# A change to a kernel

A Trainium2 kernel in raw Bass. Each change is traced through the code before it is run; then its result is given, and at the end why.

## The inputs

From the reference program:

~~~python
D_MODEL = 1024
BATCH = 1
SEQ = 512
DEPTH = 1
HEAD_DIM = 64
N_HEADS_NSA = 8
N_KV_NSA = 2
GROUP_NSA = N_HEADS_NSA // N_KV_NSA
N_HEADS_FOX = 8
MIX_WIDTH = (N_HEADS_NSA + N_HEADS_FOX) * HEAD_DIM
NSA_Q_W = N_HEADS_NSA * HEAD_DIM
NSA_KV_W = N_KV_NSA * HEAD_DIM
FOX_W = N_HEADS_FOX * HEAD_DIM
PROJ_SIZES = (NSA_Q_W, NSA_KV_W, NSA_KV_W, NSA_KV_W, NSA_KV_W, NSA_KV_W, NSA_KV_W,
              3 * N_HEADS_NSA, FOX_W, FOX_W, FOX_W, N_HEADS_FOX)
IN_WIDTH = sum(PROJ_SIZES)
D_FF = 2816
D_PLE = 256
ROPE_THETA = 500000.0
ROT_DIM = HEAD_DIM // 4
CMP_BLOCK = 32
CMP_STRIDE = 16
CMP_HIDDEN = 256
SEL_BLOCK = 64
SEL_TOPK = 16
WINDOW = 512
NSA_Q_BLOCK = 32
FOX_Q_BLOCK = 128
FORCED_SCORE = 1e6
EPS = 1e-6
NEG = -1e30
N_META = 16
HGRN_HEADS = 8
HGRN_EXPAND = 128
HGRN_FDIM = HGRN_HEADS * HGRN_EXPAND
HGRN_VDIM = D_MODEL
HGRN_HEAD_V = HGRN_VDIM // HGRN_HEADS
CONV_DIM = D_MODEL
CONV_WIDTH = 3
FFN_CONV_WIDTH = 3
CHUNK = 64
IN_TOTAL = sum(IN_SIZES)
def setup_inputs(seed=0):
    out = dict(first_inputs(seed))
    for name, value in second_inputs(seed + 1).items():
        if name != "x":
            out[name + "_2"] = value
    return out
def setup_inputs(seed=0):
    import zlib
    import numpy as np
    out = dict(_drawn_inputs(seed))
    spreads = {}
    factors = {'q_norm_nsa': 2.757,
     'k_norm_cmp': 3.819,
     'k_norm_slc': 5.796,
     'k_norm_win': 6.628,
     'cmp_pos_k': 8.0,
     'cmp_pos_v': 3.469,
     'ffn2_norm': 3.491,
     'ple_gate_norm': 6.872,
     'ple_norm': 2.844,
     'lb_param_2': 8.0,
     'attn_norm_w_2': 4.246,
     'hgrn_norm_w_2': 61.747,
     'ffn_norm_w_2': 26.692,
     'ffn_conv_b_2': 40.075,
     'final_norm_w_2': 7.79}
    for name, (base, spread) in spreads.items():
        noise = np.random.default_rng([zlib.crc32(name.encode()), seed]).standard_normal(out[name].shape)
        drawn = base * np.exp(spread * noise) if base else spread * noise
        out[name] = jnp.asarray(drawn.astype(out[name].dtype))
    for name, factor in factors.items():
        out[name] = (out[name] * factor).astype(out[name].dtype)
    return out
~~~

## The kernel

This version passes the check below. Parts that the changes do not touch are left out, as marked.

~~~python
from contextlib import ExitStack
import concourse.bass as bass
from concourse import mybir
F32 = mybir.dt.float32
F32R = mybir.dt.float32r
BF16 = mybir.dt.bfloat16
U8 = mybir.dt.uint8
ACT = mybir.ActivationFunctionType
ALU = mybir.AluOpType
AX_X = mybir.AxisListType.X
P = 128
D = 1024
KD = D // P
S = 512
M = 16
# ... lines 16 to 21 left out
NKV = 2
DP = 256
CB, CS = 32, 16
NC = (S - CB) // CS + 1
CH = 256
# ... lines 27 to 32 left out
VH = 8
HG = VH // 2
# ... lines 35 to 68 left out
        at = 0
# ... lines 70 to 86 left out
NSA_KEYS = [(b, t, g) for g in range(NKV) for b, t in enumerate((U_KS, U_KW))]
# ... lines 88 to 98 left out
def level_sequence():
    seq, b = [], 0
    for lv in range(-1, LEVELS):
        for n in range(VH):
            seq.append((lv, n, b % 7))
            b += 1
        if 1 << max(lv, 0) < M:
            seq.append((lv, META, 7))
    return seq
def meta_updates(lv):
    return 1 if lv < 0 else 0 if 1 << lv >= M else 3 if 2 << lv < M else 1
def level_updates():
    n, out = 0, {}
    for lv in range(-1, LEVELS):
        if lv >= 0:
            n += meta_updates(lv - 1)
            out[lv - 1, META] = n
        for g in range(2):
            n += 1
            out[lv, g] = n
# ... lines 119 to 125 stand in the diff
LEVEL_SEQ = level_sequence()
LEVEL_UP = level_updates()
FIRST_CP = 5
# ... lines 129 to 135 stand in the diff
    with ctx:
        place = {"end": 0}
        def area(nbytes):
            at = place["end"]
            place["end"] = at + (nbytes + 31) // 32 * 32
            return at
        base = (nc.sbuf_base + 31) // 32 * 32
        ctx.enter_context(nc.sbuf_tensor("slab", [P, SLAB // 4], F32))
        def at(name, shape, off, dt=F32):
            return nc.alloc_sbuf_tensor_at(name, shape, dt, offset=base + off)
        def sb(name, shape, dt=F32):
            n = 1 if dt == U8 else 2 if dt == BF16 else 4
            for x in shape[1:]:
                n *= x
            return at(name, shape, area(n), dt)
        h = sb("h", [P, KD, T])
        XN = area(2 * KD * T * 4)
        xh = at("xh", [P, KD, T], XN, F32R)
        xl = at("xl", [P, KD, T], XN + KD * T * 4, F32R)
        raw = sb("raw", [P, 2, UNIT])
        whi = sb("whi", [P, 2, UNIT], F32R)
        WLO = area(2 * UNIT * 4)
        wlo = at("wlo", [P, 2, UNIT], WLO, F32R)
        TMP = area(4 * T * 4)
        tmp = at("tmp", [P, 4, T], TMP)
        ident = sb("ident", [P, P])
        ident_b = sb("ident_b", [P, P], BF16)
        causal = sb("causal", [P, P], BF16)
        headones = sb("headones", [P, P])
        rot = sb("rot", [P, P])
        COS = area(2 * S * 4)
        cosb = at("cosb", [P, S], COS)
        sinb = at("sinb", [P, S], COS + S * 4)
        cmpneg = sb("cmpneg", [P, TT, 32], BF16)
        cmprow = sb("cmprow", [P, TT])
        levelmask = sb("levelmask", [P, 8, P], U8)
        cols = sb("cols", [P, 3, P])
        ones1 = sb("ones1", [P, 1])
        epsc = sb("epsc", [P, 1])
        warm = sb("warm", [P, 4])
        negones = sb("negones", [FL0 + NH, P])
        headsel = sb("headsel", [FL0 + NH, NH])
        forget_b = sb("forget_b", [FL0 + NH, 1])
        rbs = sb("rbs", [P, T])
        std = sb("std", [P, 112])
        rstd = sb("rstd", [P, 112])
        lb = sb("lb", [P, 2, 8])
        lbt = sb("lbt", [P, 4, 8])
        ttm = sb("ttm", [P, 2, VH, 8])
        AR = area(2 * FT * S * 4)
        act_h = at("act_h", [P, FT, S], AR, F32R)
        act_l = at("act_l", [P, FT, S], AR + FT * S * 4, F32R)
        x_tok = at("x_tok", [P, TT, D], AR)
        meta_tok = at("meta_tok", [M, D], AR + 16384)
        rows_t = at("rows_t", [P, 3, P], AR + 20480)
        levels_f = at("levels_f", [P, 8, P], AR + 22528)
        causal_f = at("causal_f", [P, P], AR + 26624)
        cmpneg_f = at("cmpneg_f", [P, TT, 32], AR + 27136)
# ... lines 194 to 206 stand in the diff
        vcmp = at("vcmp", [P, NKV, TT, HD], AR + U_KS * S * 4)
        cstat = sb("cstat", [P, 4, 2 * TT])
        gsig = at("gsig", [P, TT, 24], R2 + 43264)
        w2 = at("w2", [P, 2, 2, HD], R2 + 43776)
        stat = at("stat", [P, 4, 12], R2 + 44800)
        otok = at("otok", [P, TT, D], XN + 4096)
        qs = at("qs", [P, 2, S], AR + U_KC * S * 4, F32R)
        FOX_SLOT = (W_OUT1 + 1) % 2
        kfox = whi[:, FOX_SLOT, :].rearrange("p (e x s) -> p e x s", e=2, x=2)
        qfox = wlo[:, FOX_SLOT, 0:2 * S].rearrange("p (e s) -> p e s", e=2)
        negsel = at("negsel", [P, 4, P], AR + U_VW * S * 4, F32R)
        csplit = at("csplit", [P, S], AR + U_VS * S * 4, F32R)
        cum = at("cum", [NH, S], R2 + 38912)
        osq = at("osq", [P, S], XN + 28672)
        kch = at("kch", [P, 2, 64], R2 + 40960, F32R)
        flg = [at("flg_ln", [NH, S], R2 + 30720), at("flg_log", [NH, S], R2 + 36864), at("flg_in", [NH, S], R2 + 28672)]
        gateT1 = at("gateT1", [FL0 + NH, S], R2 + 40960)
# ... lines 224 to 226 left out
        plxl = at("plxl", [P, KD, T], AR + 45056 + KD * T * 4, F32R)
        out2h = at("out2h", [P, KD, T], AR + 16896, F32R)
        out2l = at("out2l", [P, KD, T], AR, F32R)
        rbsq = at("rbsq", [P, T], COS)
        gateT = at("gateT", [P, KD, S], AR)
        eT = at("eT", [P, KD, T], XN + KD * T * 4)
        p_tok = at("p_tok", [P, TT, DP], COS)
        p_h = at("p_h", [P, 2, S], COS, F32R)
        p_l = at("p_l", [P, 2, S], XN, F32R)
        Q = at("Q", [P, VH, T], AR)
        Fg = at("Fg", [P, VH, T], AR + 16896)
        V = at("V", [P, TT + 1, D], AR + 33792)
        GA = at("GA", [P, KD, T], AR + 54272)
# ... lines 240 to 246 stand in the diff
        Tev = at("Tev", [P, 4224], AR + 16896)
        Tod = at("Tod", [P, 4 * T], TMP)
        decays = at("decays", [P, UNIT], WLO + W_OUT2 % 2 * UNIT * 4)
        hgain = at("hgain", [P, KD, S], XN)
        y_tok = at("y_tok", [P, TT, D], AR + 4096)
        assert place["end"] <= SLAB, place["end"]
        ps = ctx.enter_context(nc.psum_tensor("ps", [P, 8, 512], F32))
        def sem(name):
            return ctx.enter_context(nc.semaphore(name))
        const_in = sem("const_in")
        ident_in = sem("ident_in")
        masks_in = sem("masks_in")
        gains_in = sem("gains_in")
# ... lines 260 to 309 left out
        urstd = sem("urstd")
        unorm = sem("unorm")
        urot = sem("urot")
        rope_step = sem("rope_step")
        k_hi = sem("k_hi")
        k_lo = sem("k_lo")
        q_hi = sem("q_hi")
        q_lo = sem("q_lo")
        fox_k_hi = sem("fox_k_hi")
        fox_k_lo = sem("fox_k_lo")
        fox_q_hi = sem("fox_q_hi")
        fox_q_lo = sem("fox_q_lo")
        vtr = sem("vtr")
        vf_ready = sem("vf_ready")
# ... lines 324 to 329 stand in the diff
        cmp_sq = sem("cmp_sq")
        cmp_step = sem("cmp_step")
        g_ready = sem("g_ready")
        gate_mm = sem("gate_mm")
        fl_step = sem("fl_step")
        fl_v = sem("fl_v")
        c_staged = sem("c_staged")
        score_done = sem("score_done")
        nmax_done = sem("nmax_done")
        cmax_done = sem("cmax_done")
        csum_done = sem("csum_done")
        vcmp_zero = sem("vcmp_zero")
        vcmp_ready = sem("vcmp_ready")
        exp_done = sem("exp_done")
# ... lines 344 to 398 left out
        def w_view(buf, slot, kt):
            return buf[:, slot, :].rearrange("p (k n) -> p k n", k=kt)
# ... lines 401 to 407 left out
        def made_decays(lv):
            n = S >> lv
            c = VH * (S // 2 - 2 * n)
            flat = Tod[:, 0:VH * n] if lv == 1 else decays[:, c:c + VH * n]
            return flat.rearrange("p (n b) -> p n b", n=VH)
# ... lines 413 to 435 left out
        def _(sp):
            def const(dst, src):
                sp.dma_start(dst, src).then_inc(const_in, 16)
# ... lines 439 to 450 left out
                r = 0
                for name, n in ROWS[t]:
                    sp.dma_start(rows_t[r:r + n, t, :], row_source(name)).then_inc(rows_in, 16)
                    r += n
            for name in HEAD_ROWS:
                for half in range(2):
                    sp.dma_start(rows_t[r:r + 1, 2, half * HD:(half + 1) * HD], a[name]).then_inc(rows_in, 16)
                r += 1
            for dst, src in ((levels_f, "k_levels"), (causal_f, "k_causal"), (cmpneg_f, "k_cmpneg")):
                sp.dma_start(dst[:], a[src]).then_inc(masks_in, 16)
            def constants_in():
                const(headones[:], a["k_headones"])
                const(rot[:], a["k_rot"])
                const(cosb[:], a["k_cos"])
# ... lines 465 to 470 stand in the diff
                sp.dma_start(w_view(raw, slot, kt), src).then_inc(raw_in[slot], 16)
            def col_unit(name):
                w = a[name][0].rearrange("(k p) n -> p k n", p=P)
                return lambda c: w[:, :, bass.ds(c, UC)]
            def up(first, wa, wb):
                wa, wb = col_unit(wa), col_unit(wb) if isinstance(wb, str) else wb
                s = first % 2
                if first == 0:
                    load(2, s, KD, wa(UC))
                    constants_in()
                    load(3, 1 - s, KD, wb(UC))
                with sp.Fori(2 if first == 0 else 0, F // UC) as i:
                    load(first + 2 * i, s, KD, wa(i * UC))
                    load(first + 2 * i + 1, 1 - s, KD, wb(i * UC))
# ... lines 485 to 501 left out
            def cmp_weights(n, half):
                w1_in = a[("cmp_k_w1", "cmp_v_w1")[n]][0].rearrange("(k p) n -> p k n", p=P)
                sp.dma_start(w1[:, n, 8 * half:8 * half + 8], w1_in[:, 8 * half:8 * half + 8]).then_inc(cmp_in[n], 16)
# ... lines 505 to 549 left out
        def _(pool):
# ... lines 551 to 553 left out
            def lo(u, slot, n=UNIT):
                pool.wait_ge(hi_ready, u + 1)
                for c in range(0, n, LO_PIECE):
                    d = slice(c, c + LO_PIECE)
# ... lines 558 to 566 left out
            for c in range(UNIT // LO_PIECE):
                d = slice(c * LO_PIECE, (c + 1) * LO_PIECE)
# ... lines 569 to 588 left out
            def q_lo_of(n, q, u, ready, done):
                e = n % 2
                d, other = slice(e * HD, (e + 1) * HD), slice((1 - e) * HD, (2 - e) * HD)
# ... lines 592 to 636 left out
        def _(act):
            def hi(u, slot, landed, used=None, n=UNIT):
# ... lines 639 to 641 left out
                nc.scalar.activation(whi[:, slot, 0:n], raw[:, slot, 0:n], ACT.Copy).then_inc(hi_ready, 1)
# ... lines 643 to 656 left out
            def rounded(w, n, dst, gain, c0):
                act.wait_ge(h_ready, KD * w + n + 1)
                nc.scalar.activation(dst[:, n, c0:T], h[:, n, c0:T], ACT.Copy, scale=col(gain, n)).then_inc(xh_ready, 1)
# ... lines 660 to 662 left out
            def ffn_up(g, first, conv=False, ahead=0, last=True):
                def step(i, ahead):
# ... lines 665 to 673 left out
                    for j in range(2):
                        act.wait_ge(prod_done, FT * g + 2 * i + j + 1)
                        nc.scalar.activation(act_h[:, bass.ds(2 * i + j, 1), :],
                                             tmp[:, 2 + j:3 + j, 0:S], ACT.Copy).then_inc(acth_done, 1)
# ... lines 678 to 708 left out
            nc.scalar.activation(cols[:, 0, 0:KD], ps[:, 1, 0:KD], ACT.Copy).then_inc(cols_ready, 1)
            act.wait_ge(cols_ready, 1)
            def hi_first_two():
                act.wait_ge(raw_in[1], 16)
                nc.scalar.activation(whi[:, 1, :], raw[:, 1, :], ACT.Copy).then_inc(hi_ready, 2)
            def first_hi():
                act.wait_ge(raw_in[0], 16)
                for c in range(UNIT // LO_PIECE):
                    d = slice(c * LO_PIECE, (c + 1) * LO_PIECE)
                    piece = nc.scalar.activation(whi[:, 0, d], raw[:, 0, d], ACT.Copy)
                    piece.then_inc(hi_piece, 1)
            for n in range(KD):
                act.wait_ge(h_ready, n + 1)
                nc.scalar.activation(xh[:, n, M:T], ps[:, X_BANK[n], :], ACT.Copy, scale=col("ffn1_norm", n)).then_inc(xh_ready, 1)
# ... lines 723 to 733 left out
            for t in range(3):
                r = KD if t == 0 else 0
                nc.scalar.activation(cols[:, t, r:NROWS[t]], ps[:, 4, t * P + r:t * P + NROWS[t]], ACT.Copy).then_inc(cols_ready, 1)
            nc.scalar.activation(h[:, :, 0:M], ps[:, 4, 384:384 + KD * M].rearrange("p (n m) -> p n m", n=KD), ACT.Copy).then_inc(meta_ready, 1)
# ... lines 738 to 749 left out
                t = NORMED[n]
                act.wait_ge(u_ready, taken(t))
                if n:
                    act.wait_ge(ussq, n)
                nc.scalar.activation(tmp[:, 0, 0:S], uT[:, t, :], ACT.Square).then_inc(usq, 1)
            def head_std(n):
                act.wait_ge(ussq, n + 1)
                if n:
                    act.wait_ge(unorm, n)
                nc.scalar.activation(tmp[:, 1, 0:S], ps[:, SUM_BANK, :], ACT.Sqrt, bias=epsc[:, 0:1], scale=1.0 / HD).then_inc(ustd, 1)
            def windows(t, kind):
                for par in range(2):
                    for g in range(NKV):
# ... lines 763 to 768 stand in the diff
                        if of == g:
                            nc.scalar.activation(ksel[e * HD:(e + 1) * HD, g, b, 0, :], uT[g * HD:(g + 1) * HD, t, :], ACT.Copy).then_inc(k_hi, 1)
            def values(n):
                act.wait_ge(vtr, n + 1)
                nc.scalar.activation(vtok[:, :, n * P:(n + 1) * P], ps[:, turn_bank(n), :].rearrange("p (i d) -> p i d", i=TT),
                                     ACT.Copy).then_inc(v_ready, 1)
            def fox_values(b):
                act.wait_ge(tiles_done, tile0(W_IN1) + 12 + 8 + b + 1)
                for i in range(2 * (b % 2), 2 * (b % 2) + 2):
                    nc.scalar.activation(vtok[:, i, 2 * P + b // 2 * UC:2 * P + (b // 2 + 1) * UC], ps[:, b, i % 2 * UC:(i % 2 + 1) * UC],
                                         ACT.Copy, scale=rstd[:, 1 + i:2 + i]).then_inc(vf_ready, 1)
            def stage_q(n):
                d = slice(n % 2 * HD, (n % 2 + 1) * HD)
                nc.scalar.activation(qs[d, n % 2, :], uT[d, U_QA + n // 2, :], ACT.Copy).then_inc(q_hi, 1)
            def stage_fox_q(n):
                d = slice(n % 2 * HD, (n % 2 + 1) * HD)
                nc.scalar.activation(qfox[d, n % 2, :], uT[d, U_QF + n // 2, :], ACT.Copy).then_inc(fox_q_hi, 1)
# ... lines 786 to 790 left out
            head_std(1)
            head_square_of(2)
            act.wait_ge(u_ready, taken(U_VC))
            windows(U_VC, 1)
            head_std(2)
            head_square_of(3)
            hi_one(GATE_UNIT, KD * P)
            head_std(3)
            head_square_of(4)
            head_std(4)
            head_square_of(5)
            act.wait_ge(rope_step, 3)
            windows(U_KC, 0)
            hi_one(W_IN1 + 6)
# ... lines 805 to 810 stand in the diff
            head_std(7)
            head_square_of(8)
# ... lines 813 to 820 stand in the diff
            for c in range(3):
                nc.scalar.activation(gsig[:, :, GATE_OF[c]:24:3], ps[:, SMALL_BANK, 0:TT * 24].rearrange("p (i n) -> p i n", i=TT)[:, :, c:24:3],
                                     ACT.Sigmoid).then_inc(g_ready, 1)
            act.wait_ge(fl_v, 2)
            nc.scalar.activation(flg[1][:], flg[0][:], ACT.Exp).then_inc(fl_step, 1)
# ... lines 826 to 831 stand in the diff
                    nc.scalar.activation(hid[:, 1 - n, mt, :, 0:NC], ps[:, SMALL_BANK, c0:c0 + NKV * NC].rearrange("p (g n) -> p g n", g=NKV),
                                         ACT.Silu).then_inc(hid_ready, 1)
            hi_one(W_IN1 + 10)
            head_square_of(10)
            keys_hi(1)
            head_std(10)
            head_square_of(11)
            act.wait_ge(cmp_mm, 2)
            nc.scalar.activation(kcsq[:], ps[:, SMALL_BANK, HID0:HID0 + 64], ACT.Square).then_inc(cmp_sq, 1)
            hi_one(W_IN1 + 11)
            head_std(11)
            head_square_of(12)
            act.wait_ge(cmp_mm, 3)
            nc.scalar.activation(kcr[:], ps[:, SMALL_BANK, HID0 + 192:HID0 + 256], ACT.Sqrt, bias=epsc[:, 0:1], scale=1.0 / HD).then_inc(cmp_sq, 1)
# ... lines 846 to 855 left out
            nc.scalar.activation(kch[:, 0, :], kcmp[:], ACT.Copy).then_inc(k_hi, 1)
            act.wait_ge(vcmp_zero, 1)
            for i in range(TT):
                r = slice(32 * i, 32 * i + 32)
                nc.scalar.activation(vcmp[r, :, i, :], ps[r, SMALL_BANK, HID0 + 64:HID0 + 192].rearrange("p (g d) -> p g d", g=NKV),
                                     ACT.Copy).then_inc(vcmp_ready, 1)
# ... lines 862 to 881 left out
            for s in range(NS + LAG_T):
# ... lines 883 to 907 left out
                if s >= LAG_T:
# ... lines 909 to 913 left out
                    nc.scalar.activation(probT[:, q % 3, 0:i + 1, :],
                                         ps[:, 3 + q % 3, 0:(i + 1) * P].rearrange("p (k q) -> p k q", k=i + 1),
                                         ACT.Copy).then_inc(ptev_done, 1)
# ... lines 917 to 921 left out
            for n in range(KD):
                act.wait_ge(otr, n + 1)
                gain = col("out_norm_nsa", n) if n < 4 else col("out_norm_fox", n - 4)
                nc.scalar.activation(mixh[:, n, M:T], ps[:, 4 + n % 4, :], ACT.Copy, scale=gain).then_inc(xh_ready, 1)
# ... lines 926 to 933 left out
            for e in range(2):
                nc.scalar.activation(p_h[:, e, :], ps[:, 4 + e, :], ACT.Copy).then_inc(ph_ready, 1)
            ffn_up(1, W_UP2, ahead=1, last=False)
            for n in range(KD):
                act.wait_ge(tiles_done, tile0(W_PLP) + n + 1)
                nc.scalar.activation(eT[:, n, M:T], ps[:, E_BANK[n], :], ACT.Copy).then_inc(e_ready, 1)
# ... lines 940 to 971 left out
            nc.scalar.activation(x_meta[:, :, 0:32], xh[:, :, 0:32].bitcast(F32), ACT.Copy).then_inc(xm_made, 1)
            nc.scalar.activation(x_meta[:, :, 32:48], xl[:, :, 0:M].bitcast(F32), ACT.Copy).then_inc(xm_made, 1)
# ... lines 974 to 988 left out
            def meta_rest(u):
# ... lines 990 to 992 left out
                nc.scalar.activation(vmeta[:, u % 2, :], ps[32:32 + M, 3 * (u % 2), 0:UC], ACT.Copy).then_inc(vm_copied, 1)
# ... lines 994 to 1000 left out
            for g in range(VH // 2):
                heads = slice(2 * g, 2 * g + 2)
                nc.scalar.activation(K[:, heads, :], Fg[:, heads, :], ACT.Copy, scale=-1.0, bias=1.0).then_inc(k_made, 1)
            hi_one(W_IN2 + 37)
            for idx, (lv, n, bank) in enumerate(LEVEL_SEQ):
                if FIRST_CP <= lv < 7:
                    act.wait_ge(lev_mm, idx + 1)
                    w = 1 << lv
                    for r in range(0, P, 2 * w):
                        last = nc.scalar.activation(Ad[r:r + w, n, :].rearrange("p (i t) -> p i t", i=TT)[:, :, r + w:r + 2 * w],
                                                    ps[r:r + w, bank, :].rearrange("p (i t) -> p i t", i=TT)[:, :, r + w:r + 2 * w], ACT.Copy)
                    last.then_inc(lev_cp, 1)
                if lv >= 7:
# ... lines 1014 to 1016 left out
                    nc.scalar.activation(dst, ps[:, bank, 0:w], ACT.Copy).then_inc(lev_cp, 1)
# ... lines 1018 to 1025 left out
            def out_rounded(n):
                act.wait_ge(normed, n + 1)
                nc.scalar.activation(out2h[:, n, :], GA[:, n, :], ACT.Copy).then_inc(xh_ready, 1)
            for n in range(VH + 3):
                if n < VH:
# ... lines 1031 to 1033 left out
                    nc.scalar.activation(Amx[:, n % 2, :], ps[0:M, 2 + n % 2, :], ACT.Copy).then_inc(amx_cp, 1)
# ... lines 1035 to 1040 left out
                if n in range(1, VH + 1):
# ... lines 1042 to 1052 left out
            for n in range(KD):
# ... lines 1054 to 1056 left out
                nc.scalar.activation(hgain[:, n, :], h[:, n, M:T], ACT.Copy, scale=col("final_norm_w_2", n)).then_inc(hg_ready, 1)
# ... lines 1058 to 1061 left out
            for i in range(TT):
                act.wait_ge(fT, i + 1)
                nc.scalar.activation(y_tok[:, i, 0:S], ps[:, i, :], ACT.Copy, scale=rstd[:, 1 + i:2 + i]).then_inc(f_ready[0], 1)
        @block.vector
        def _(dve):
# ... lines 1067 to 1201 left out
            def positions(n, kind):
                dve.wait_ge(blk_cp, 4 * (n + 1))
                t, r = column("cmp_pos_v" if kind else "cmp_pos_k")
                pos = cols[:, t, r:r + 16].unsqueeze(2).to_broadcast([P, 16, NC])
                for g in range(NKV):
                    nc.vector.tensor_tensor(blk[:, kind, :, g, 0:NC], blk[:, kind, :, g, 0:NC], pos, ALU.add).then_inc(blk_ready, 1)
            for n in range(5):
                take(n)
            dve.wait_ge(const_in, 16 * N_CONST)
# ... lines 1211 to 1218 left out
            take(7)
            positions(0, 1)
            head_norm(3)
            take(8)
            rope(1)
            head_norm(4)
            take(9)
            rope(2)
            head_norm(5)
            dve.wait_ge(tiles_done, used_count(GATE_UNIT))
            nc.vector.tensor_tensor(gateT1[:], ps[0:FL0 + NH, 2, :], rbs[0:FL0 + NH, M:T], ALU.mult).then_inc(u_ready, 1)
            positions(1, 0)
            rope(3)
            take_fox(0)
# ... lines 1233 to 1239 stand in the diff
            take_fox(2)
            dve.wait_ge(gate_mm, 1)
            dve.wait_ge(fl_v, 1)
            nc.vector.memset(hid[:], 0.0).then_inc(hid_zero, 1)
            nc.vector.scalar_tensor_tensor(flg[0][:], flg[2][:], -1.0, flg[2][:], ALU.mult, ALU.min).then_inc(fl_v, 1)
            rope(6)
            head_norm(7)
            take_fox(3)
            head_norm(8)
            take_fox(4)
            head_norm(9)
            take_fox(5)
# ... lines 1252 to 1257 stand in the diff
            for i in range(TT):
                gc = gsig[:, i, :].rearrange("p (n c) -> p n c", c=3)[:, :, GATE_OF[0]]
                nc.vector.tensor_scalar(gc, gc, cmprow[:, i:i + 1], None, ALU.mult).then_inc(gc_ready, 1)
            take_fox(6)
            head_norm(10)
            take_fox(7)
            head_norm(11)
            dve.wait_ge(vtr, 1)
            dve.wait_ge(fl_v, 4)
            nc.vector.tensor_scalar(csplit[:], rbs[:, M:T], 0.0, None, ALU.mult).then_inc(fl_v, 1)
            dve.wait_ge(fl_v, 5)
            nc.vector.tensor_copy(csplit[0:NH, :], cum[:]).then_inc(fl_v, 1)
            dve.wait_ge(fl_v, 6)
            nc.vector.tensor_tensor(csplit[FL0:FL0 + NH, :], cum[:], csplit[0:NH, :].bitcast(F32), ALU.subtract).then_inc(fl_v, 1)
# ... lines 1272 to 1275 left out
            nc.vector.scalar_tensor_tensor(kcmp[:], ps[:, SMALL_BANK, HID0:HID0 + 64], col("k_norm_cmp"), kcr[:], ALU.mult, ALU.mult).then_inc(cmp_step, 1)
# ... lines 1277 to 1486 left out
            for u in range(4):
                dve.wait_ge(tiles_done, used_count(W_IN2 + 32 + u))
                dve.wait_ge(vm_copied, u + 1)
                f = slice(u * UC, (u + 1) * UC)
# ... lines 1491 to 1512 left out
            nc.vector.memset(Am[:], 0.0).then_inc(am_zero, 1)
            dve.wait_ge(am_zero, 1)
            idx = 0
            def select(lv, last):
                nonlocal idx
                while True:
# ... lines 1519 to 1521 left out
                    if lv < 7 and n == META:
                        nc.vector.copy_predicated(Am[:], levelmask[0:M, lv + 1, 0:M].unsqueeze(1).to_broadcast([M, VH, M]),
                                                  ps[0:M, bank, 0:VH * M].rearrange("p (n m) -> p n m", n=VH)).then_inc(lev_sel, 1)
# ... lines 1525 to 1535 left out
            def meta_update(lv):
# ... lines 1537 to 1539 left out
                elif H < M:
                    mb = M // (2 * H)
                    mt = pairs(Fg, 0, M, 1)[:, :, :, :, 0] if lv == 0 else \
                        ttm[:, lv % 2, :, 0:2 * mb].rearrange("p n (b e) -> p n b e", e=2)
                    mk = pairs(K, 0, M, H)[:, :, :, 0, :]
                    link(nc.vector.tensor_tensor(mk, mk, mt[:, :, :, 1].unsqueeze(3).to_broadcast([P, VH, mb, H]), ALU.mult))
                    if 2 * H < M:
                        mq = pairs(Q, 0, M, H)[:, :, :, 1, :]
                        link(nc.vector.tensor_tensor(mq, mq, mt[:, :, :, 0].unsqueeze(3).to_broadcast([P, VH, mb, H]), ALU.mult))
                        link(nc.vector.tensor_tensor(ttm[:, (lv + 1) % 2, :, 0:mb], mt[:, :, :, 0], mt[:, :, :, 1], ALU.mult))
                assert up_n[0] == LEVEL_UP[lv, META]
            for lv in range(-1, LEVELS):
                H = 1 << max(lv, 0)
                for g in range(2):
                    heads = slice(HG * g, HG * (g + 1))
# ... lines 1555 to 1589 left out
            def meta_gated():
                gain = col("hgrn_norm_w_2")
                heads = lambda x: x.rearrange("p (n m) -> p n m", n=VH)
# ... lines 1593 to 1598 left out
            for n in range(VH + 2):
                if n == 1:
                    meta_gated()
                if n < VH:
                    head_scaled(n)
                if n in range(1, VH + 1):
# ... lines 1605 to 1623 left out
        def _(pe):
            mm = nc.tensor.matmul
            def products(j, e, slot, xs, splits, banks, k):
                wh, wl = w_view(whi, slot, KD), w_view(wlo, slot, KD)
                for q, (w, x) in enumerate(((wh, xs[0]), (wl, xs[0]), (wh, xs[1]))):
                    for c0, n, b in splits:
                        last = mm(ps[:, j * banks + b, 0:n], w[:, k, e * P:(e + 1) * P], x[:, k, c0:c0 + n],
# ... lines 1631 to 1676 left out
            def norm_sums(m, x_only, at_=0, total=3):
# ... lines 1678 to 1680 left out
                for i, c0 in enumerate(c0s):
                    last = mm(ps[:, SSQ, f + i:f + i + 1], tmp[:, total, c0:c0 + P], ones1[:], start=True, stop=True)
# ... lines 1683 to 1686 left out
            def spread(colof, x_only, bank):
                if x_only:
                    for i in range(TT):
                        last = mm(ps[:, bank, i * P:(i + 1) * P], colof(1 + i).to_broadcast([P, P]), ident[:], start=True, stop=True)
                    return last
                mm(ps[:, bank, 0:M], colof(0)[0:M].to_broadcast([M, P]), ident[0:M, 0:M], start=True, stop=True)
                for i in range(TT):
                    c = M + i * P
                    while c < M + (i + 1) * P:
# ... lines 1696 to 1698 left out
                        last = mm(ps[:, bank + b, c - b * HB:end - b * HB], colof(1 + i).to_broadcast([P, P]),
# ... lines 1700 to 1719 left out
            def ffn_down(g, first, conv=False):
# ... lines 1721 to 1736 left out
                def unit(u, slot, k, start=False, stop=False):
# ... lines 1738 to 1740 left out
                    for n in range(KD):
                        if start:
                            bank_free(n)
                        for e in range(2):
                            for q, (w, x) in enumerate(((wh, act_h), (wl, act_h), (wh, act_l))):
                                last = mm(ps[:, n, :], w[:, e, n * P:(n + 1) * P],
# ... lines 1747 to 1774 left out
            mm(ps[:, 0, 0:1], ident[:], ones1[:], start=True, stop=True).then_inc(tiles_done, 1)
# ... lines 1776 to 1803 left out
            def gate_tile():
# ... lines 1805 to 1807 left out
                for k in range(KD):
                    for q, (w, x) in enumerate(((gh, xh), (gl, xh), (gh, xl))):
                        last = mm(ps[:, 2, :], w[:, k, :], x[:, k, M:T], start=(k == 0 and q == 0), stop=(k == KD - 1 and q == 2))
# ... lines 1811 to 1816 left out
            def fox_values(b):
# ... lines 1818 to 1822 left out
                for i in range(2 * (b % 2), 2 * (b % 2) + 2):
                    for k in range(KD):
                        for q, (w, x) in enumerate(((wh, xh), (wl, xh), (wh, xl))):
                            last = mm(ps[:, b, i % 2 * UC:(i % 2 + 1) * UC], x[:, k, M + i * P:M + (i + 1) * P], w[:, k, :],
                                      start=(k == 0 and q == 0), stop=(k == KD - 1 and q == 2))
                last.then_inc(tiles_done, 1)
            def square_sum(n):
                pe.wait_ge(usq, n + 1)
                if n:
                    pe.wait_ge(ustd, n)
                mm(ps[:, SUM_BANK, :], headones[:], tmp[:, 0, 0:S], start=True, stop=True).then_inc(ussq, 1)
            def turned(n):
                t = ROPED[n]
                if t in NORMED:
                    pe.wait_ge(unorm, NORMED.index(t) + 1)
                else:
                    pe.wait_ge(u_ready, taken(t))
                if n >= 2:
                    pe.wait_ge(rope_step, 3 * n - 4)
                mm(ps[:, turn_bank(n), :], rot[:], uT[:, t, :], start=True, stop=True).then_inc(urot, 1)
            def hidden(n):
# ... lines 1844 to 1855 stand in the diff
                    last = nc.tensor.transpose(ps[:, SMALL_BANK, i * 24:(i + 1) * 24], gateT1[0:24, i * P:(i + 1) * P], ident[0:24, 0:24])
                last.then_inc(gate_mm, 1)
            def compressed():
                pe.wait_ge(hid_ready, 4)
                pe.wait_ge(cmp_out_in, 32)
                for e in range(2):
                    for kt in range(2):
                        last = mm(ps[e * HD:(e + 1) * HD, SMALL_BANK, HID0:HID0 + 64], w2[:, 0, kt, :],
                                  hid[:, 0, kt, :, :].rearrange("p g n -> p (g n)"), start=(kt == 0), stop=(kt == 1))
                last.then_inc(cmp_mm, 1)
                for g in range(NKV):
                    c0 = HID0 + 64 + 64 * g
                    for i in range(TT):
                        for kt in range(2):
                            last = mm(ps[32 * i:32 * i + 32, SMALL_BANK, c0:c0 + 64], hid[:, 1, kt, g, :], w2[:, 1, kt, :],
                                      start=(kt == 0), stop=(kt == 1))
                last.then_inc(cmp_mm, 1)
            def compressed_sum():
                pe.wait_ge(cmp_sq, 1)
                mm(ps[:, SMALL_BANK, HID0 + 192:HID0 + 256], headones[:], kcsq[:], start=True, stop=True).then_inc(cmp_mm, 1)
# ... lines 1876 to 1884 left out
            pe.wait_ge(const_in, 16 * N_CONST)
# ... lines 1886 to 1888 left out
            in_tile(6)
            square_sum(2)
            turned(0)
            in_tile(7)
            square_sum(3)
            turned(1)
            in_tile(8)
            square_sum(4)
            turned(2)
            in_tile(9)
            square_sum(5)
            gate_tile()
            turned(3)
            fox_tile(0)
# ... lines 1903 to 1908 stand in the diff
            fox_tile(2)
            square_sum(7)
            turned(6)
            fox_tile(3)
# ... lines 1913 to 1918 stand in the diff
            square_sum(10)
            compressed()
            fox_tile(7)
            square_sum(11)
            compressed_sum()
            fox_values(0)
            square_sum(12)
            values(0)
            fox_values(1)
            square_sum(13)
            values(1)
            fox_values(2)
            fox_values(3)
            for s in range(NS + LAG_V):
                if s < NS:
# ... lines 1934 to 1951 left out
                    if b == CMP:
                        mm(out_, ident_b[:], cmpneg[:].rearrange("p i k -> p (i k)"), start=True, stop=False, skip_group_check=True)
                        for t in range(TT):
                            for x in range(2):
                                last = mm(out_[:, 32 * t:32 * t + 32], q_[:, e, t * P:(t + 1) * P], kch[:, x, 32 * it:32 * it + 32],
                                          start=False, stop=(x == 1), skip_group_check=True)
                    else:
                        mm(ps[:, s % 3, w - P:w], ident_b[:], causal[:], start=True, stop=False, skip_group_check=True)
                        keys = [kfox[:, e, x, 0:w] if b == FOX else ksel[:, it, b, x, 0:w] for x in range(2)]
                        if b == FOX:
                            mm(out_, negsel[:, n % 4, :], csplit[:, 0:w], start=False, stop=False, skip_group_check=True)
                        for x in range(2):
                            last = mm(out_, q_[:, e, i * P:(i + 1) * P], keys[x], start=False, stop=(x == 1), skip_group_check=True)
# ... lines 1965 to 1978 left out
                if s >= LAG_V:
# ... lines 1980 to 1985 left out
                    if b == CMP:
                        if n == 0:
                            pe.wait_ge(vcmp_ready, TT)
                        last = mm(ps[:, 6 + q % 2, 0:TT * HD], probT[:, q % 3, 0, :], vcmp[:, n // 4].rearrange("p i d -> p (i d)"),
                                  start=True, stop=True)
                    else:
                        v0 = 2 * P + 2 * HD * (n // 2) if b == FOX else b * P + HD * (n // 4)
                        for k in range(i + 1):
                            last = mm(o, probT[:, q % 3, k, :], vtok[:, k, v0:v0 + 2 * HD], start=(k == 0), stop=(k == i))
                    last.then_inc(pv_done, 1)
            def turned_out(n):
                if n >= 4:
                    pe.wait_ge(xl_ready, 2 * KD + n - 3)
                for i in range(TT):
                    pe.wait_ge(diag_made, n // 4 * TT + i + 1)
                    last = mm(ps[:, 4 + n % 4, i * P:(i + 1) * P], otok[:, i, n * P:(n + 1) * P], diag[:, n // 4, i, :],
# ... lines 2002 to 2033 left out
            def embed(n, first, second):
                parts = [((wh, p_h), (wl, p_h)), ((wh, p_l),)]
                for part in range(2):
                    if not (first, second)[part]:
                        continue
                    for k in range(2):
                        for q, (w, x) in enumerate(parts[part]):
                            last = mm(ps[:, E_BANK[n], :], w[:, k, n * P:(n + 1) * P], x[:, k, :],
# ... lines 2042 to 2070 left out
            for u in range(4):
# ... lines 2072 to 2076 left out
                for g in range(TT + 1):
                    c0 = 0 if g == 0 else M + (g - 1) * P
                    for k in range(KD):
                        if g == 0:
                            if u == 0 and k == 0:
                                pe.wait_ge(xm_made, 2)
                            mm(ps[0:48, 3 * (u % 2), 0:UC], x_meta[:, k, :], wh[:, k, :], start=(k == 0), stop=False, skip_group_check=True)
                            mm(ps[0:32, 3 * (u % 2), 0:UC], xh[:, k, 0:32], wl[:, k, :], start=False, stop=(k == KD - 1), skip_group_check=True)
                            continue
                        for q, (w, x) in enumerate(((wh, xh), (wl, xh), (wh, xl))):
                            last = mm(ps[:, 3 * (u % 2) + g // 2, g % 2 * UC:(g % 2 + 1) * UC], x[:, k, c0:c0 + P], w[:, k, :],
# ... lines 2088 to 2091 left out
            for idx, (lv, n, bank) in enumerate(LEVEL_SEQ):
                if lv < 0:
                    pe.wait_ge(k_made, VH // 2 if n == META else n // 2 + 1)
# ... lines 2095 to 2109 left out
                xc = lambda i, k=1: slice(M + i * P, M + (i + k) * P)
                if n == META:
                    for m in range(VH):
                        last = mm(ps[0:M, bank, m * M:(m + 1) * M], K[:, m, 0:M], Q[:, m, 0:M], start=True, stop=True)
                elif lv < 7:
                    for i in range(TT):
                        last = mm(ps[:, bank, i * P:(i + 1) * P], K[:, n, xc(i)], Q[:, n, xc(i)], start=True, stop=True)
                elif lv == 7:
                    for i in range(2):
                        last = mm(ps[:, bank, i * P:(i + 1) * P], K[:, n, xc(2 * i)], Q[:, n, xc(2 * i + 1)], start=True, stop=True)
                else:
                    for i in range(2):
                        last = mm(ps[:, bank, i * 2 * P:(i + 1) * 2 * P], K[:, n, xc(i)], Q[:, n, xc(2, 2)], start=True, stop=True)
                last.then_inc(lev_mm, 1)
            pe.wait_ge(lev_up, LEVEL_UP[LEVELS - 1, META])
            pe.wait_ge(lev_cp, (LEVELS - FIRST_CP) * VH)
            pe.wait_ge(lev_sel, LEVEL_CP0)
            def meta_scores(n):
                if n >= 2:
                    pe.wait_ge(amx_cp, n - 1)
                mm(ps[0:M, 2 + n % 2, :], K[:, n, 0:M], Q[:, n, M:T], start=True, stop=True).then_inc(amx_mm, 1)
            def head_out(n):
                f = slice(n * P, (n + 1) * P)
# ... lines 2133 to 2135 left out
                for i in range(TT):
                    mm(o[:, i * P:(i + 1) * P], Ad[:, n, i * P:(i + 1) * P], V[:, 1 + i, f], start=(i == 0), stop=False, skip_group_check=True)
                for i in range(2):
                    mm(o[:, (2 * i + 1) * P:(2 * i + 2) * P], Tod[:, 64 + n * 256 + i * P:64 + n * 256 + (i + 1) * P], V[:, 1 + 2 * i, f],
                       start=False, stop=False, skip_group_check=True)
                for i in range(2):
                    for t in range(2):
                        c0 = 128 + n * 512 + i * 256 + t * P
                        mm(o[:, (2 + t) * P:(3 + t) * P], Tev[:, c0:c0 + P], V[:, 1 + i, f], start=False, stop=False, skip_group_check=True)
                pe.wait_ge(amx_cp, n + 1)
                for i in range(TT):
                    last = mm(o[:, i * P:(i + 1) * P], Amx[:, n % 2, i * P:(i + 1) * P], V[0:M, 0, f], start=False, stop=True, skip_group_check=True)
# ... lines 2148 to 2161 left out
            for n in range(VH):
                last = mm(ps[:, 7, n * M:(n + 1) * M], V[0:M, 0, n * P:(n + 1) * P], Am[:, n, :], start=True, stop=True)
            last.then_inc(meta_mm, 1)
            pe.wait_ge(lo_ready, W_OUT2 + 1)
            for n in range(VH + 2):
                if n < VH:
                    head_out(n)
                if n == 0:
                    pe.wait_ge(meta_sq, 1)
                    mm(ps[:, 7, P:2 * P], ones1[:, 0:1].to_broadcast([P, P]), rbs[:, 0:P], start=True, stop=True).then_inc(meta_mm, 1)
                if n + 2 < VH:
# ... lines 2173 to 2213 left out
def constants():
    import numpy as np
    f = np.float32
    r = np.arange(P)
    out = {"k_ident": np.eye(P, dtype=f)}
    out["k_causal"] = np.where(r[None, :] > r[:, None], f(NEG), f(0))
    out["k_headones"] = (r[:, None] // HD == r[None, :] // HD).astype(f)
    rot_dim = HD // 4
    half = rot_dim // 2
    turn = np.zeros((P, P), f)
    cos, sin = np.ones((P, S), f), np.zeros((P, S), f)
    inv = (500000.0 ** (-np.arange(0, rot_dim, 2, dtype=np.float64) / rot_dim)).astype(f)
    ang = (np.arange(S, dtype=f)[None, :] * inv[:, None]).astype(f)
    for b in range(0, P, HD):
        for j in range(half):
            turn[b + half + j, b + j] = -1.0
            turn[b + j, b + half + j] = 1.0
# ... lines 2231 to 2236 stand in the diff
    out["k_cmpneg"] = np.where(seen, f(0), f(NEG)).astype(f)
    out["k_cmprow"] = (t >= CB - 1).astype(f)
    out["k_headsel"] = np.concatenate([np.eye(NH, dtype=f), np.zeros((FL0 - NH, NH), f), np.eye(NH, dtype=f)])
    lev = np.zeros((P, 8, P), f)
    lev[:, 0] = np.eye(P, dtype=f)
    for l in range(7):
        w = 1 << l
        same = r[:, None] // (2 * w) == r[None, :] // (2 * w)
        lev[:, l + 1] = same & (r[:, None] // w % 2 == 0) & (r[None, :] // w % 2 == 1)
    out["k_levels"] = lev
    return out
def kernel(**inputs):
    import numpy as np
    import concourse.bacc as bacc
# ... lines 2251 to 2253 left out
    for name, v in [(n, inputs[n]) for n in _IN] + list(constants().items()):
        v = np.ascontiguousarray(v)
        arrays["in_" + name] = v
        a[name] = nc.dram_tensor("in_" + name, v.shape, mybir.dt.from_np(v.dtype), kind="ExternalInput").ap()
    out = nc.dram_tensor("out", (1, S, D), F32, kind="ExternalOutput").ap()
    build(nc, a, out)
    return run(nc, [arrays], core_ids=[0]).results[0]["out"]
~~~

## The check

Each version is built for the chip and then run in the instruction-level simulator with its race detector on. The run must end, and the outputs must be finite and agree with the reference within bounds. A version can fail by a data race, a semaphore race, a deadlock, NaN or inf, wrong values, a read of memory that it has not written, or a refusal by the build. The simulator fills memory that was never written with NaN and refuses most reads of bytes that still belong to an earlier tile.

## Change 1, to the kernel above

~~~diff
--- before.py
+++ after.py
@@ -119,7 +119,7 @@
     out[LEVELS - 1, META] = n
     return out
 SUM_BANK, SMALL_BANK = 4, 7
-HID0 = 128
+HID0, PART0 = 128, 256
 META = -1
 E_BANK = [6, 7, 0, 1, 4, 5, 6, 7]
 X_BANK = [2, 3, 4, 5, 6, 7, 2, 3]
@@ -129,7 +129,7 @@
 LEVEL_CP0 = sum(lv < FIRST_CP for lv, _, _ in LEVEL_SEQ)
 P2 = 5
 N_ROWS = sum(len(r) for r in ROWS[1:]) + 2 * len(HEAD_ROWS)
-N_CONST = 7
+N_CONST = 8
 SLAB = 212800
 def build(nc, a, out):
     ctx = ExitStack()
@@ -194,13 +194,14 @@
         uT = at("uT", [P, U_N, S], AR)
         R2 = AR + U_N * S * 4
         w1 = at("w1", [P, 2, 16, CH], R2)
-        blk = at("blk", [P, 2, 16, NKV, 32], R2 + 32768)
+        blk = at("blk", [P, 2, 16, NKV, NC], R2 + 32768)
         vtok = at("vtok", [P, TT, 768], R2)
         ksel = at("ksel", [P, NKV, 2, 2, S], R2 + 12288, F32R)
         prob = at("prob", [P, 3, S], R2 + 28672)
         probT = at("probT", [P, 3, TT, P], R2 + 34816)
         diag = at("diag", [P, 2, TT, P], R2 + 28672)
         hid = at("hid", [P, 2, 2, NKV, 32], R2 + 40960)
+        hpart = [blk[:, kind].rearrange("p k g n -> p (k g n)")[:, 2 * CH:3 * CH] for kind in range(2)]
         kcmp = at("kcmp", [P, 64], R2 + 41984)
         kcsq = at("kcsq", [P, 64], R2 + 42240)
         kcr = at("kcr", [P, 64], R2 + 42496)
@@ -240,7 +241,9 @@
         YB = at("YB", [P, KD, T], AR + 71168)
         K = at("K", [P, VH, T], XN)
         Ad = at("Ad", [P, VH, S], XN + 16896)
-        Am = sb("Am", [M, VH, M])
+        AM = area(VH * M * 4)
+        Am = at("Am", [M, VH, M], AM)
+        fold = at("fold", [P, 64], AM)
         Amx = at("Amx", [M, 2, S], COS)
         vmeta = at("vmeta", [M, 2, UC], COS)
         x_meta = at("x_meta", [P, KD, 48], COS + T * 4, F32R)
@@ -324,6 +327,8 @@
         v_ready = sem("v_ready")
         blk_cp = sem("blk_cp")
         blk_ready = sem("blk_ready")
+        hid_part = sem("hid_part")
+        hpart_cp = sem("hpart_cp")
         hid_mm = sem("hid_mm")
         hid_ready = sem("hid_ready")
         cmp_mm = sem("cmp_mm")
@@ -465,6 +470,7 @@
                 const(sinb[:], a["k_sin"])
                 const(cmprow[:], a["k_cmprow"])
                 const(headsel[:], a["k_headsel"])
+                const(fold[:], a["k_fold"])
                 const(forget_b[FL0:FL0 + NH, :], a["b_forget"].rearrange("a n -> n a"))
             def load(u, slot, kt, src):
                 sp.wait_ge(lo_ready, u - 1)
@@ -763,6 +769,12 @@
                         s0 = uT[g * HD:(g + 1) * HD, t, par:par + 1]
                         win = bass.AP(tensor=s0.tensor, offset=s0.offset, ap=[s0.ap[0], [2, CB // 2], [CS, NC]])
                         nc.scalar.activation(blk[par * HD:(par + 1) * HD, kind, :, g, 0:NC], win, ACT.Copy).then_inc(blk_cp, 1)
+            def hidden_parts(n):
+                act.wait_ge(hid_part, n + 1)
+                for e in range(2):
+                    r = slice(64 * e, 64 * e + NKV * NC)
+                    last = nc.scalar.activation(hpart[1 - n][r, :], ps[r, SMALL_BANK, PART0:PART0 + CH], ACT.Copy)
+                last.then_inc(hpart_cp, 1)
             def keys_hi(g):
                 for b, t, of in NSA_KEYS:
                     for e in range(2):
@@ -805,6 +817,7 @@
             head_std(5)
             hi_one(W_IN1 + 7)
             head_square_of(6)
+            hidden_parts(0)
             hi_one(W_IN1 + 8)
             head_std(6)
             head_square_of(7)
@@ -813,8 +826,8 @@
             hi_one(W_IN1 + 9)
             head_std(8)
             head_square_of(9)
+            hidden_parts(1)
             act.wait_ge(rope_step, 3 * len(ROPED))
-            act.wait_ge(hid_mm, 4)
             keys_hi(0)
             head_std(9)
             act.wait_ge(gate_mm, 1)
@@ -826,6 +839,7 @@
             act.wait_ge(fl_step, 1)
             nc.scalar.activation(flg[0][:], flg[1][:], ACT.Ln, bias=1.0).then_inc(fl_step, 1)
             act.wait_ge(hid_zero, 1)
+            act.wait_ge(hid_mm, 4)
             for n in range(2):
                 for mt in range(2):
                     c0 = HID0 + HD * (2 * n + mt)
@@ -1233,7 +1247,7 @@
             rope(4)
             take_fox(1)
             dve.wait_ge(u_ready, 11)
-            dve.wait_ge(hid_mm, 2)
+            dve.wait_ge(hid_part, 1)
             nc.vector.tensor_scalar(flg[2][:], gateT1[FL0:FL0 + NH, :], forget_b[FL0:FL0 + NH, 0:1], None, ALU.add).then_inc(fl_v, 1)
             rope(5)
             head_norm(6)
@@ -1252,6 +1266,7 @@
             dve.wait_ge(fl_step, 2)
             nc.vector.scalar_tensor_tensor(flg[1][:], flg[2][:], 0.0, flg[0][:], ALU.min, ALU.subtract).then_inc(fl_v, 1)
             dve.wait_ge(fl_v, 3)
+            dve.wait_ge(hid_mm, 2)
             nc.vector.tensor_tensor_scan(cum[:], ones1[0:8, 0:1].to_broadcast([8, S]), flg[1][:], 0.0,
                                          ALU.mult, ALU.add).then_inc(fl_v, 1)
             dve.wait_ge(g_ready, 3)
@@ -1844,12 +1859,19 @@
                 kind = 1 - n
                 pe.wait_ge(cmp_in[kind], 32)
                 pe.wait_ge(blk_ready, 2 * (n + 1))
+                if n:
+                    pe.wait_ge(hpart_cp, n)
+                for kt in range(16):
+                    r = slice(64 * (kt % 2), 64 * (kt % 2) + NKV * NC)
+                    last = mm(ps[r, SMALL_BANK, PART0:PART0 + CH], blk[:, kind, kt].rearrange("p g n -> p (g n)"), w1[:, kind, kt, :],
+                              start=(kt < 2), stop=(kt >= 14))
+                last.then_inc(hid_part, 1)
+            def hidden_sum(n):
+                pe.wait_ge(hpart_cp, n + 1)
                 for mt in range(2):
                     c0 = HID0 + HD * (2 * n + mt)
-                    for kt in range(16):
-                        last = mm(ps[:, SMALL_BANK, c0:c0 + NKV * NC], w1[:, kind, kt, mt * P:(mt + 1) * P], blk[:, kind, kt, :, 0:NC],
-                                  start=(kt == 0), stop=(kt == 15))
-                    last.then_inc(hid_mm, 1)
+                    mm(ps[:, SMALL_BANK, c0:c0 + NKV * NC], hpart[1 - n][:, mt * P:(mt + 1) * P], fold[:, 0:NKV * NC],
+                       start=True, stop=True).then_inc(hid_mm, 1)
             def gates_turned():
                 pe.wait_ge(u_ready, 11)
                 for i in range(TT):
@@ -1903,6 +1925,7 @@
             hidden(0)
             turned(4)
             fox_tile(1)
+            hidden_sum(0)
             square_sum(6)
             turned(5)
             gates_turned()
@@ -1913,6 +1936,7 @@
             square_sum(8)
             hidden(1)
             fox_tile(4)
+            hidden_sum(1)
             square_sum(9)
             fox_tile(5)
             fox_tile(6)
@@ -2231,6 +2255,7 @@
             for d in (j, half + j):
                 cos[b + d], sin[b + d] = np.cos(ang[j]), np.sin(ang[j])
     out["k_rot"], out["k_cos"], out["k_sin"] = turn, cos, sin
+    out["k_fold"] = ((r[:, None] % 64 == np.arange(64)[None, :]) & (r[:, None] % 64 < NKV * NC)).astype(f)
     t = np.arange(S).reshape(TT, P).T
     n = np.arange(32)
     seen = (n[None, None, :] < NC) & (CS * n[None, None, :] + CB - 1 <= t[:, :, None])
~~~

### Trace

**Step 1. Hunks.**
1. `PART0 = 256`: a column offset in PSUM bank 7.
2. `N_CONST` goes from 7 to 8.
3. The last dimension of `blk` goes from 32 to `NC` = 31.
4. `hpart[kind]` is a view of `blk[:, kind]`, flat elements 512:768.
5. `fold` [128,64] is placed on the bytes of `Am`.
6. New semaphores `hid_part`, `hpart_cp`.
7. A DMA fills `fold`, counted on `const_in`.
8. ACT `hidden_parts(n)` copies `ps[r, 7, 256:512]` into `hpart[1-n]`.
9. `hidden_parts(0)` and `(1)` are placed; the ACT wait `hid_mm>=4` leaves its place before `keys_hi(0)`.
10. That wait now stands before the Silu loop.
11. The DVE wait before the `flg[2]` write becomes `hid_part>=1`; `hid_mm>=2` is added before the `cum` scan.
12. PE `hidden` swaps operands; new `hidden_sum` multiplies by `fold`; both calls are placed.
13. `k_fold` is defined.

**Step 2. Constants and space.** The `const` calls were headones, rot, cos, sin, cmprow, headsel, forget_b, which is 7; `fold` makes 8. `Am` takes 8·16·4 = 512 bytes, `fold` 256, so `place["end"]` is unchanged. `memset(Am)` runs on DVE long after DVE's wait on `const_in` and after attention, which follows `hidden_sum` on PE.

**Step 3. New matmuls.** The stationary operand is 128 by 62 fp32, the moving operand 128 by 256, and the output has 62 partitions starting at 0 or 64. Even `kt` writes quadrants 0-1, odd `kt` quadrants 2-3. `kt=0` and `kt=1` each start a group; 14 and 15 stop. The Trainium skill, "PSUM — Partial Sum Buffer", states that groups in different quadrants of one bank are independent, so neither start clears the other's bits. `hidden_sum` gives out[m,j] = hpart[j,m] + hpart[64+j,m], the even and odd halves added.

**Step 4. What `hidden_sum` reads.** It reads all 128 partitions of `hpart`, while ACT writes rows 0:62 and 64:126. Are rows 62, 63, 126, 127 unwritten? A kind holds 16·2·31 = 992 elements, and `windows` covers both `par` halves, both `g`, all 16 k and `0:NC`, so with the dimension at 31 every element is written and finite. `fold` is zero on those rows through `r % 64 < 62`. ACT overwrites `blk[:, kind]` only after `hid_part>=n+1`, attached to the last matmul reading it.

**Step 5. Bytes relative to R2.** `w1` 0:32768 (kind 0 is 0:16384, kind 1 is 16384:32768). `blk` kind 0 is 32768:36736, kind 1 is 36736:40704. `hpart[0]` is 34816:35840, `hpart[1]` is 38784:39808. `ksel` is 12288:28672. `flg[2]` is 28672:30720, `flg[0]` 30720:32768, `flg[1]` 36864:38912, `cum` 38912:40960.
- `flg[2]` lies in `w1` kind 1, read only by `hidden(0)`; `hid_part>=1` orders the write. `flg[0]` follows on `fl_v>=1`.
- `cum` overlaps `hpart[1]`; `hid_mm>=2` is the end of `hidden_sum(0)`.
- `keys_hi(0)` writes `ksel` 12288:20480, over `w1` kinds 0 and 1. ACT has passed `hid_part>=2` in `hidden_parts(1)`, which replaces the removed wait.
- `flg[1]` overlaps `hpart[1]` in 38784:38912 on partitions 0:8. Its first write is the ACT Exp after `fl_v>=2`. DVE waited on `gate_mm>=1` before that increment. `gates_turned` follows `hidden_sum(0)` on PE, where matmuls complete in order, so the read has finished.

**Step 6. Bank 7 columns.** PE order: `hidden(0)` 256:512, `hidden_sum(0)` 128:190 and 192:254, `gates_turned` 0:96, `hidden(1)` 256:512, `hidden_sum(1)` 256:318 and 320:382, `compressed` 128:320. `hidden(1)` waits `hpart_cp>=1` and `hidden_sum(1)` waits `hpart_cp>=2`, so the parts are copied out before being overwritten. `gates_turned` follows `hidden_sum(0)`, which waited `hpart_cp>=1`, so ACT's first read is over.

**Step 7. Deadlock.** `hidden_parts(0)` comes after `head_square_of(6)`; PE reaches `hidden(0)` needing `blk_ready>=2`, given early, and fox units that ACT's earlier `hi_one` calls supply. `hidden_sum(0)` comes after `fox_tile(1)`; ACT has issued `hi_one(W_IN1+7)` by then. `hidden_parts(1)` follows `head_square_of(9)` and `hi_one(W_IN1+9)`; `hidden(1)` follows `square_sum(8)`, which needs only `usq>=9` and `ustd>=8`. `head_square_of(9)` needs `ussq>=9`, also from `square_sum(8)`, and `u_ready`. The `take` and `fox_tile` bodies are left out, so the `u_ready` count is not traced. `head_std(9)` now depends on `square_sum(9)`, behind `hidden_sum(1)`, behind `hpart_cp>=2`, which ACT gave earlier. The printed waits form no cycle.

**Step 8. The moved `hid_mm>=4` wait.** ACT reads bank 7 columns 0:96 in the Sigmoid loop. Before, `hid_mm>=4` stood ahead of it and kept PE's last hidden write out of the bank. Now the wait comes after. Can `hidden_sum(1)` write bank 7 while the Sigmoid reads it? ACT runs `head_std(9)` first, which waits `ussq>=10`. That increment sits on the `square_sum(9)` matmul, issued after `hidden_sum(1)`. The Trainium skill, "TensorE: Matmul & The Clock Gate", states that matmuls end in program order, so `hidden_sum(1)` has completed. The next PE write to bank 7 is `compressed`, behind `hid_ready>=4`, given after the Sigmoid on ACT.

**Step 9. `gateT1` and `hid`.** Both start at 40960, past the end of `blk` at 40704. `memset(hid)` waits `gate_mm>=1` and `fl_v>=1`, unchanged, and the Silu waits `hid_zero>=1` and `hid_mm>=4`. It reads columns c0:c0+62 in (g n) order, matching index j = 31g + n from step 3.

**Step 10. Neighbours of the new ACT copies.** `hidden_parts` writes two disjoint row ranges, with the increment on the second copy; the ACT queue is strict FIFO. The previous writers of those bytes are ACT `windows` and DVE `positions`, ordered through `blk_ready`, then `hid_part`. The Exp write into 38784:38912 comes after ACT's own write there, ordered by `hpart_cp`, PE, `gate_mm`, `fl_v`. `probT` later covers `hpart[0]` at 34816; it is written on ACT after `hid_mm>=4`. `hidden_parts(1)` reads bank 7 while PE runs `fox_tile(4)`; its bank is in omitted lines. Semaphore counts: `hid_part` and `hpart_cp` reach 1 then 2 from a single engine each; `hid_mm` reaches 2 then 4.

**Step 11. Weighing.** No printed line gives a certain fault. The riskiest new accesses are the 128-row read of `hpart`, closed by `blk` shrinking to `NC`, and the Sigmoid read of bank 7, closed by `act.wait_ge(ussq, n + 1)` in `head_std(9)`. Remaining risk lies in two accumulation groups interleaved in one bank, which differ in quadrant, and in orders that rest on PE completion order. The version is expected to pass.

Verdict before the run: it passes the check (chance of passing: 72 in 100).

### Result

The version passed the check. It also gave the right result on a Trainium2 chip.

## Why change 1 passed

A near version read memory that it had not written, or went out of bounds:

~~~text
RuntimeError: Attempt to read data for sbuf tensor hpart1_96 (id: 54) accessed memory that's potentially conflicting with
  - blk_89 (line 145, 
~~~

From that version to this one:

~~~diff
--- before.py
+++ after.py
@@ -201,6 +201,6 @@
         probT = at("probT", [P, 3, TT, P], R2 + 34816)
         diag = at("diag", [P, 2, TT, P], R2 + 28672)
-        hpart = [at(f"hpart{kind}", [P, CH], R2 + 32768 + 4096 * kind + 2048) for kind in range(2)]
         hid = at("hid", [P, 2, 2, NKV, 32], R2 + 40960)
+        hpart = [blk[:, kind].rearrange("p k g n -> p (k g n)")[:, 2 * CH:3 * CH] for kind in range(2)]
         kcmp = at("kcmp", [P, 64], R2 + 41984)
         kcsq = at("kcsq", [P, 64], R2 + 42240)
~~~

The most fragile access is the matmul in `hidden_sum`. It reads all 128 partitions of `hpart[1 - n][:, mt * P:(mt + 1) * P]`, while `hidden_parts` writes only rows 0:62 and 64:126.

The deciding rule comes from the check's description and the message: for most reads, the bytes must have been written under the tensor that reads them and still belong to it.

Here `hpart` is the view `blk[:, kind].rearrange("p k g n -> p (k g n)")[:, 2 * CH:3 * CH]`, so rows 62, 63, 126 and 127 are read as `blk`. With the last dimension at `NC`, `windows` fills all 16·2·31 = 992 elements of a kind on every partition. Those rows are therefore finite, and `k_fold` is zero on them.

The near version declared `hpart1` as its own tensor at `R2 + 32768 + 4096 * kind + 2048`, bytes R2+38912 to R2+39936, inside kind 1 of `blk` (36736:40704). Nothing wrote the four rows under the new name, and the message pairs `hpart1_96` with `blk_89`. It does not name the reader; that is likely the first matmul of `hidden_sum(0)`, since n = 0 uses `hpart[1]`. Those rows would still hold finite `blk` data multiplied by zero, so the refusal likely concerns the checker only; the near version on a chip is not run.

The trace in hindsight. Step 4 decided it: the four uncopied rows hold written `blk` data and meet zeros in `fold`. It left unsaid that the read is accepted because `hpart` keeps the name `blk`; step 11 credits only "`blk` shrinking to `NC`".

Step 5 is false in "`keys_hi(0)` writes `ksel` 12288:20480": it writes index 0 only, 12288:14336 and 16384:18432. Both `w1` kinds are still touched, so the ordering argument stands.

Steps 2, 7 and 10 rested on left-out lines (the waits before `memset(Am)`, the `u_ready` counts, the bank of `fox_tile(4)`). Step 10 took FIFO order as completion order for the two copies. The run ended with no race reported, and the chip run gave right values with the two interleaved groups.

To carry over. When a new staging buffer reuses another tensor's bytes and its reader covers more partitions than its writer, check who wrote the remaining rows and under which name. A view of a fully written tensor is accepted by the simulator while the bytes still belong to that tensor, whereas a separately declared tensor on such bytes was refused.
